# Repacking the output-projection and mixing weights in the shared weight ring, and loading the first expert's slabs earlier

A Trainium2 kernel in raw Bass, reviewed for correctness before it was run.

## The reference

~~~python
import jax, jax.numpy as jnp
from jax import lax
import numpy as np
D_MODEL = 1024
BATCH = 1
SEQ = 512
DEPTH = 1
HEAD_DIM = 64
NSA_HEADS = 8
NSA_KV_GROUPS = 2
FOX_HEADS = 8
ROT_DIM = HEAD_DIM // 4
ROPE_THETA = 500000.0
CMP_BLOCK = 32
CMP_STRIDE = 16
SEL_BLOCK = 64
N_SEL = 8
WINDOW = 512
Q_BLOCK = 128
N_EXPERTS = 32
TOP_K = 4
D_FF = D_MODEL
SWIGLU_ALPHA = 1.702
SWIGLU_LIMIT = 7.0
MOE_BLOCK = 128
NORM_EPS = 1e-6
NEG = -1e30
FORCE_BONUS = 1e4
NSA_Q = NSA_HEADS * HEAD_DIM
NSA_KV = NSA_KV_GROUPS * HEAD_DIM
NSA_GATE = NSA_HEADS * 3
FOX_W = FOX_HEADS * HEAD_DIM
IN_SIZES = [NSA_Q, NSA_KV, NSA_KV, NSA_KV, NSA_KV, NSA_KV, NSA_KV, NSA_GATE, FOX_W, FOX_W, FOX_W, FOX_HEADS, D_MODEL, D_MODEL]
IN_COLS = sum(IN_SIZES)
IN_SPLITS = [int(v) for v in np.cumsum(IN_SIZES)[:-1]]
kernel_name = 'hybrid_nsa_fox_moe_block'
def rms_norm(x, g):
    xf = x.astype(jnp.float32)
    y = xf * lax.rsqrt(jnp.mean(xf * xf, axis=-1, keepdims=True) + NORM_EPS)
    return (y * g.astype(jnp.float32)).astype(x.dtype)
def masked_softmax(logits, mask):
    l = jnp.where(mask, logits.astype(jnp.float32), NEG)
    return jnp.where(mask, jax.nn.softmax(l, axis=-1), 0.0)
def partial_rope(x, positions):
    freqs = ROPE_THETA ** (-jnp.arange(0, ROT_DIM, 2, dtype=jnp.float32) / ROT_DIM)
    ang = positions.astype(jnp.float32)[..., None] * freqs
    cos, sin = jnp.cos(ang)[:, :, None, :], jnp.sin(ang)[:, :, None, :]
    xr = x[..., :ROT_DIM].astype(jnp.float32)
    x1, x2 = xr[..., :ROT_DIM // 2], xr[..., ROT_DIM // 2:]
    rot = jnp.concatenate([x1 * cos - x2 * sin, x2 * cos + x1 * sin], axis=-1)
    return jnp.concatenate([rot.astype(x.dtype), x[..., ROT_DIM:]], axis=-1)
def compress_blocks(kv, pos_emb, w1, w2):
    B, S, G, DH = kv.shape
    n_c = (S - CMP_BLOCK) // CMP_STRIDE + 1
    idx = np.arange(n_c)[:, None] * CMP_STRIDE + np.arange(CMP_BLOCK)[None, :]
    blk = kv[:, idx] + pos_emb[None, None, :, None, :]
    blk = jnp.moveaxis(blk, 3, 2).reshape(B, n_c, G, CMP_BLOCK * DH)
    return jax.nn.gelu(blk @ w1) @ w2
def nsa_mixer(q, k_c, v_c, k_s, v_s, k_w, v_w, gate_logits, positions, cmp_pos_emb, cmp_w1, cmp_w2):
    B, S = q.shape[:2]
    G, HPG, DH = NSA_KV_GROUPS, NSA_HEADS // NSA_KV_GROUPS, HEAD_DIM
    scale = DH ** -0.5
    n_q = S // Q_BLOCK
    q = q.reshape(B, S, NSA_HEADS, DH)
    k_c, v_c, k_s, v_s, k_w, v_w = [a.reshape(B, S, G, DH) for a in (k_c, v_c, k_s, v_s, k_w, v_w)]
    t = jnp.arange(S)
    kcmp = compress_blocks(k_c, cmp_pos_emb[0], cmp_w1[0], cmp_w2[0])
    vcmp = compress_blocks(v_c, cmp_pos_emb[1], cmp_w1[1], cmp_w2[1])
    n_c = kcmp.shape[1]
    cmp_end = jnp.arange(n_c) * CMP_STRIDE + CMP_BLOCK - 1
    cmp_mask = cmp_end[None, :] <= t[:, None]
    qg = q.reshape(B, S, G, HPG, DH)
    logits = jnp.einsum('bsghd,bcgd->bghsc', qg, kcmp) * scale
    p_cmp = masked_softmax(logits, cmp_mask)
    o_c = jnp.einsum('bghsc,bcgd->bsghd', p_cmp.astype(vcmp.dtype), vcmp).reshape(B, S, NSA_HEADS, DH)
    n_sb = S // SEL_BLOCK
    n_sel = min(N_SEL, n_sb)
    ci = np.arange(n_c)[:, None] * CMP_STRIDE
    sj = np.arange(n_sb)[None, :] * SEL_BLOCK
    overlap = jnp.asarray(((ci < sj + SEL_BLOCK) & (ci + CMP_BLOCK > sj)).astype(np.float32))
    imp = jnp.einsum('bghsc,cj->bgsj', p_cmp, overlap)
    blk_id = jnp.arange(n_sb)[None, :]
    cur = (t // SEL_BLOCK)[:, None]
    valid = blk_id * SEL_BLOCK <= t[:, None]
    forced = (blk_id == 0) | (blk_id == cur) | (blk_id == cur - 1)
    score = jnp.where(forced, imp + FORCE_BONUS, jnp.where(valid, imp, NEG))
    _, sel_idx = lax.top_k(score, n_sel)
    q_r = partial_rope(q, positions).reshape(B, S, G, HPG, DH)
    k_s = partial_rope(k_s, positions)
    k_w = partial_rope(k_w, positions)
    q_blk = jnp.moveaxis(q_r.reshape(B, n_q, Q_BLOCK, G, HPG, DH), 1, 0)
    ks_blk = k_s.reshape(B, n_sb, SEL_BLOCK, G, DH).transpose(0, 3, 1, 2, 4)
    vs_blk = v_s.reshape(B, n_sb, SEL_BLOCK, G, DH).transpose(0, 3, 1, 2, 4)
    idx_blk = jnp.moveaxis(sel_idx.reshape(B, G, n_q, Q_BLOCK, n_sel), 2, 0)
    bi = jnp.arange(B)[:, None, None, None]
    gi = jnp.arange(G)[None, :, None, None]
    def sel_step(args):
        qb, ib, i = args
        tq = i * Q_BLOCK + jnp.arange(Q_BLOCK)
        kg = ks_blk[bi, gi, ib]
        vg = vs_blk[bi, gi, ib]
        lg = jnp.einsum('bqghd,bgqnkd->bgqhnk', qb, kg) * scale
        kpos = ib[..., None] * SEL_BLOCK + jnp.arange(SEL_BLOCK)
        mask = (kpos <= tq[:, None, None])[:, :, :, None].reshape(B, G, Q_BLOCK, 1, n_sel * SEL_BLOCK)
        p = masked_softmax(lg.reshape(B, G, Q_BLOCK, HPG, n_sel * SEL_BLOCK), mask)
        p = p.reshape(B, G, Q_BLOCK, HPG, n_sel, SEL_BLOCK).astype(vg.dtype)
        return jnp.einsum('bgqhnk,bgqnkd->bqghd', p, vg)
    o_s = lax.map(sel_step, (q_blk, idx_blk, jnp.arange(n_q)))
    o_s = jnp.moveaxis(o_s, 0, 1).reshape(B, S, NSA_HEADS, DH)
    kw_pad = jnp.pad(k_w, ((0, 0), (WINDOW, 0), (0, 0), (0, 0)))
    vw_pad = jnp.pad(v_w, ((0, 0), (WINDOW, 0), (0, 0), (0, 0)))
    def win_step(args):
        qb, i = args
        start = i * Q_BLOCK
        kb = lax.dynamic_slice_in_dim(kw_pad, start, WINDOW + Q_BLOCK, axis=1)
        vb = lax.dynamic_slice_in_dim(vw_pad, start, WINDOW + Q_BLOCK, axis=1)
        kpos = start - WINDOW + jnp.arange(WINDOW + Q_BLOCK)
        tq = start + jnp.arange(Q_BLOCK)
        mask = (kpos[None, :] <= tq[:, None]) & (kpos[None, :] > tq[:, None] - WINDOW) & (kpos[None, :] >= 0)
        lg = jnp.einsum('bqghd,bkgd->bgqhk', qb, kb) * scale
        p = masked_softmax(lg, mask[:, None, :]).astype(vb.dtype)
        return jnp.einsum('bgqhk,bkgd->bqghd', p, vb)
    o_w = lax.map(win_step, (q_blk, jnp.arange(n_q)))
    o_w = jnp.moveaxis(o_w, 0, 1).reshape(B, S, NSA_HEADS, DH)
    g = jax.nn.sigmoid(gate_logits.reshape(B, S, NSA_HEADS, 3)).astype(q.dtype)
    o = g[..., 0:1] * o_c + g[..., 1:2] * o_s + g[..., 2:3] * o_w
    return o.reshape(B, S, NSA_HEADS * DH)
def fox_mixer(q, k, v, f_logit, f_bias):
    B, S = q.shape[:2]
    H, DH = FOX_HEADS, HEAD_DIM
    scale = DH ** -0.5
    n_q = S // Q_BLOCK
    q, k, v = [a.reshape(B, S, H, DH) for a in (q, k, v)]
    log_f = jax.nn.log_sigmoid(f_logit.astype(jnp.float32) + f_bias.astype(jnp.float32))
    c = lax.cumsum(log_f, axis=1).transpose(0, 2, 1)
    q_blk = jnp.moveaxis(q.reshape(B, n_q, Q_BLOCK, H, DH), 1, 0)
    c_blk = jnp.moveaxis(c.reshape(B, H, n_q, Q_BLOCK), 2, 0)
    kpos = jnp.arange(S)
    def step(args):
        qb, cq, i = args
        tq = i * Q_BLOCK + jnp.arange(Q_BLOCK)
        lg = jnp.einsum('bqhd,bshd->bhqs', qb, k).astype(jnp.float32) * scale + (cq[..., None] - c[:, :, None, :])
        p = masked_softmax(lg, kpos[None, :] <= tq[:, None]).astype(v.dtype)
        return jnp.einsum('bhqs,bshd->bqhd', p, v)
    o = lax.map(step, (q_blk, c_blk, jnp.arange(n_q)))
    return jnp.moveaxis(o, 0, 1).reshape(B, S, H * DH)
def moe(h, router_w, router_b, w1, b1, w2, b2):
    B, S, D = h.shape
    T = B * S
    xt = h.reshape(T, D)
    logits = (xt @ router_w + router_b).astype(jnp.float32)
    top_v, top_i = lax.top_k(logits, TOP_K)
    gate = jax.nn.softmax(top_v, axis=-1)
    A = T * TOP_K
    flat_e = top_i.reshape(A)
    flat_tok = jnp.repeat(jnp.arange(T, dtype=jnp.int32), TOP_K)
    flat_w = gate.reshape(A)
    order = jnp.argsort(flat_e, stable=True)
    se, stok, sw = flat_e[order], flat_tok[order], flat_w[order]
    counts = jnp.zeros((N_EXPERTS,), jnp.int32).at[flat_e].add(1)
    padded = (counts + MOE_BLOCK - 1) // MOE_BLOCK * MOE_BLOCK
    start = jnp.cumsum(counts) - counts
    pend = jnp.cumsum(padded)
    pstart = pend - padded
    dest = pstart[se] + jnp.arange(A, dtype=jnp.int32) - start[se]
    nb = -(-A // MOE_BLOCK) + N_EXPERTS
    buf_tok = jnp.full((nb * MOE_BLOCK,), T, jnp.int32).at[dest].set(stok)
    buf_w = jnp.zeros((nb * MOE_BLOCK,), jnp.float32).at[dest].set(sw)
    blk_e = jnp.minimum(jnp.searchsorted(pend, jnp.arange(nb, dtype=jnp.int32) * MOE_BLOCK, side='right'), N_EXPERTS - 1)
    xin = jnp.concatenate([xt, jnp.zeros((1, D), xt.dtype)], axis=0)[buf_tok].reshape(nb, MOE_BLOCK, D)
    def expert_block(args):
        xb, e = args
        hc = xb @ w1[e] + b1[e]
        gt = jnp.minimum(hc[:, :D_FF], SWIGLU_LIMIT)
        up = jnp.clip(hc[:, D_FF:], -SWIGLU_LIMIT, SWIGLU_LIMIT)
        glu = gt * jax.nn.sigmoid(SWIGLU_ALPHA * gt)
        return ((up + 1.0) * glu) @ w2[e] + b2[e]
    y = lax.map(expert_block, (xin, blk_e)).reshape(nb * MOE_BLOCK, D)
    y = y * buf_w[:, None].astype(y.dtype)
    out = jnp.zeros((T + 1, D), y.dtype).at[buf_tok].add(y)[:T]
    return out.reshape(B, S, D)
def setup_inputs(seed: int = 0) -> dict:
    key = jax.random.key(seed)
    ks = jax.random.split(key, 20)
    L, D, E, F = DEPTH, D_MODEL, N_EXPERTS, D_FF
    nrm = lambda k, shape: jax.random.normal(k, shape, jnp.float32)
    return {
        'x': nrm(ks[0], (BATCH, SEQ, D)),
        'positions': jax.random.randint(ks[1], (BATCH, 1), 0, 1024, jnp.int32) + jnp.arange(SEQ, dtype=jnp.int32)[None, :],
        'norm1_g': 1.0 + 0.02 * nrm(ks[2], (L, D)),
        'w_in': nrm(ks[3], (L, D, IN_COLS)) * D ** -0.5,
        'cmp_pos_emb': 0.1 * nrm(ks[4], (L, 2, CMP_BLOCK, HEAD_DIM)),
        'cmp_w1': nrm(ks[5], (L, 2, CMP_BLOCK * HEAD_DIM, HEAD_DIM)) * (CMP_BLOCK * HEAD_DIM) ** -0.5,
        'cmp_w2': nrm(ks[6], (L, 2, HEAD_DIM, HEAD_DIM)) * HEAD_DIM ** -0.5,
        'fox_f_bias': 2.0 + 0.5 * nrm(ks[7], (L, FOX_HEADS)),
        'w_proj_nsa': nrm(ks[8], (L, NSA_Q, D)) * NSA_Q ** -0.5,
        'w_proj_fox': nrm(ks[9], (L, FOX_W, D)) * FOX_W ** -0.5,
        'w_out': nrm(ks[10], (L, D, D)) * D ** -0.5,
        'norm2_g': 1.0 + 0.02 * nrm(ks[11], (L, D)),
        'router_w': nrm(ks[12], (L, D, E)) * D ** -0.5,
        'router_b': 0.01 * nrm(ks[13], (L, E)),
        'expert_w1': nrm(ks[14], (L, E, D, 2 * F)) * D ** -0.5,
        'expert_b1': 0.01 * nrm(ks[15], (L, E, 2 * F)),
        'expert_w2': nrm(ks[16], (L, E, F, D)) * F ** -0.5,
        'expert_b2': 0.01 * nrm(ks[17], (L, E, D)),
        'norm_f_g': 1.0 + 0.02 * nrm(ks[18], (D,)),
    }
def reference(x, positions, norm1_g, w_in, cmp_pos_emb, cmp_w1, cmp_w2, fox_f_bias, w_proj_nsa, w_proj_fox, w_out, norm2_g, router_w, router_b, expert_w1, expert_b1, expert_w2, expert_b2, norm_f_g):
    for l in range(DEPTH):
        h = rms_norm(x, norm1_g[l])
        (nq, nkc, nvc, nks, nvs, nkw, nvw, ngate, fq, fk, fv, ff, gate_nsa, gate_fox) = jnp.split(h @ w_in[l], IN_SPLITS, axis=-1)
        o_nsa = nsa_mixer(nq, nkc, nvc, nks, nvs, nkw, nvw, ngate, positions, cmp_pos_emb[l], cmp_w1[l], cmp_w2[l])
        o_fox = fox_mixer(fq, fk, fv, ff, fox_f_bias[l])
        mixed = jax.nn.sigmoid(gate_nsa) * (o_nsa @ w_proj_nsa[l]) + jax.nn.sigmoid(gate_fox) * (o_fox @ w_proj_fox[l])
        x = x + mixed @ w_out[l]
        x = x + moe(rms_norm(x, norm2_g[l]), router_w[l], router_b[l], expert_w1[l], expert_b1[l], expert_w2[l], expert_b2[l])
    return rms_norm(x, norm_f_g)
_drawn_inputs = setup_inputs
def setup_inputs(seed=0):
    import zlib
    import numpy as np
    out = dict(_drawn_inputs(seed))
    spreads = {}
    factors = {'expert_b1': 8.0, 'expert_b2': 8.0, 'norm_f_g': 2.908}
    for name, (base, spread) in spreads.items():
        noise = np.random.default_rng([zlib.crc32(name.encode()), seed]).standard_normal(out[name].shape)
        drawn = base * np.exp(spread * noise) if base else spread * noise
        out[name] = __import__('jax').numpy.asarray(drawn.astype(out[name].dtype))
    for name, factor in factors.items():
        out[name] = (out[name] * factor).astype(out[name].dtype)
    return out
~~~

## The kernel before

This version passed the check below.

Parts that the change does not touch are left out, as marked.

~~~python
from contextlib import ExitStack
import numpy as np
import concourse.bass as bass
from concourse import mybir
F32 = mybir.dt.float32
BF16 = mybir.dt.bfloat16
F16 = mybir.dt.float16
I32 = mybir.dt.int32
ALU = mybir.AluOpType
ACT = mybir.ActivationFunctionType
AX = mybir.AxisListType
P = 128
S = 512
D = 1024
NT = S // P
NK = D // P
DH = 64
NH = 8
G = 2
HPG = NH // G
CB, CS = 32, 16
NC = (S - CB) // CS + 1
ROT = DH // 4
E = 32
TOPK = 4
F = D
TG = 32
NG = 3
CAP = NG * TG
MAX_EXTRA = (TOPK * S - 1) // (CAP + 1)
NX = 24
EPS = 1e-6
UNPLACED = 1024.0
PIECE = 2048.0
HOT_PARTS = ((0, 4), (4, 16), (16, E))
NEG = -1e30
SCALE = DH ** -0.5
ALPHA, LIMIT = 1.702, 7.0
SIZES = [NH * DH] + [G * DH] * 6 + [NH * 3] + [NH * DH] * 3 + [NH, D, D]
(C_Q, C_KC, C_VC, C_KS, C_VS, C_KW, C_VW, C_GATE, C_FQ, C_FK, C_FV, C_FF, C_GN, C_GF) = [
    int(v) for v in np.cumsum([0] + SIZES[:-1])]
N_SMALL = C_FQ - C_KC + NH
N_VW = P + NH * 3 + NH
NCP = 32
P_OFF = {3: 0, 2: 512, 0: 896, 1: 1024}
P_LEN = 1280
PT_OFF = {0: 0, 1: 4, 3: 7, 2: 8}
PT_FILLS = [[(0, 0), (0, 1), (0, 2), (0, 3)], [(1, 1), (1, 2), (1, 3), (3, 3)], [(2, 2), (2, 3)]]
SCORE_ORDER = [(1, 1), (0, 3), (1, 3), (0, 0), (0, 2), (1, 0), (1, 2), (0, 1)]
MAGIC = 1.5 * 2.0 ** 23
TWO_PI = 2 * np.pi
# ... lines 52 to 66 left out
PAIRS = NH // 2
PRE = (["hT%d" % c for c in range(NK)] + ["kc", "vc", "ks", "kw", "vs", "vw0", "vw1", "gn0", "gf0", "swks", "swkw",
       "ffT", "gn1", "gf1", "hkv", "cq", "gn2", "gf2", "kcmp", "vcmp", "q", "gn3", "gf3", "swq"])
BANKS = 8
SHARED, O_BANK, W0, W1 = 2, 5, 6, 7
NSA_BODY = [("cmp", W1), ("q", W0), ("gn", W1), ("pc", W0), ("swq", W0), ("gf", W0)]
NSA_LAST = [("cmp", W1), ("fq", W0), ("fk", W1), ("pc", W0), ("fv", W0)]
FOX_BODY = [("fq", W0), ("fk", W1), ("fv", W0)]
FOX_LAST = [("gn", W0), ("gf", W1)]
GATES_PRE = NK - PAIRS
class Fills:
    def __init__(self, start, names, i=0):
        self.bank = dict(names)
        self.at = {}
        self.per = {W0: 0, W1: 0}
        for n, b in names:
            self.at[n] = start[b] + self.per[b]
            self.per[b] += 1
        self.i = i
    def __call__(self, name):
        b = self.bank[name]
        return b, self.at[name] + self.i * self.per[b]
class PreFills:
    def __call__(self, name):
# ... lines 91 to 94 left out
N_NSA = {b: sum(n % BANKS == b for n in range(len(PRE))) for b in (W0, W1)}
N_NSA_LAST = later(N_NSA, NSA_BODY, PAIRS - 1)
N_FOX = later(N_NSA_LAST, NSA_LAST, 1)
N_FOX_LAST = later(N_FOX, FOX_BODY, PAIRS - 1)
N_WORK = later(N_FOX_LAST, FOX_LAST, 1)
DVE_NSA = 27
DVE_FOX = 9
def hybrid_block(nc, x, positions, norm1_g, w_in, cmp_pos_emb, cmp_w1, cmp_w2, fox_f_bias, w_proj_nsa,
                 w_proj_fox, w_out, norm2_g, router_w, router_b, expert_w1, expert_b1, expert_w2,
                 expert_b2, norm_f_g, rope_freqs, out):
    with ExitStack() as ctx:
        def sb(name, shape, dt=F32):
            return ctx.enter_context(nc.sbuf_tensor(name, shape, dt))
        def sem(name):
            return ctx.enter_context(nc.semaphore(name))
        x_v = x[0].rearrange("(t p) d -> p t d", p=P)
        w_in_v = w_in[0].rearrange("(c p) n -> p c n", p=P)
        w_out_v = w_out[0].rearrange("(c p) n -> p c n", p=P)
        out_v = out[0].rearrange("(t p) d -> p t d", p=P)
        decay_d = nc.dram_tensor("decay", (2, NH, S), F32, kind="Internal").ap()
        ring = sb("ring", [P, 12, 2048])
        stage = ring[:, 6:12, :].rearrange("p a b -> p (a b)")
        ring_f = ring[:, 0:6, :].rearrange("p a b -> p (a b)")
        w_gate = [[ring_f[:, 1024 * (2 * b + n):1024 * (2 * b + n + 1)].rearrange("p (c n) -> p c n", c=NK)
                   for n in range(2)] for b in range(2)]
        gate_raw = ring_f[:, 4096:4096 + NK * 2 * S].rearrange("p (c n s) -> p c n s", c=NK, n=2)
        def staged(at, *dims):
            n = int(np.prod(dims))
            v = stage[:, at:at + n]
            return v.rearrange("p (a b) -> p a b", a=dims[0]) if len(dims) == 2 else v.rearrange(
                "p (a b c) -> p a b c", a=dims[0], b=dims[1])
        w_small = staged(0, NK, N_SMALL)
        o1 = NK * N_SMALL
        w_q = staged(o1, NK, P)
        o2 = o1 + NK * P
        w_c1 = staged(o2, 2, 16, DH)
        w_c2 = staged(o2 + 2 * 16 * DH, 2, DH)
        pos_c = staged(o2 + 2 * 16 * DH + 2 * DH, 2, 16)
        w_fox = staged(0, 3, NK, P)
        xs = sb("xs", [P, NT, D])
        hT = sb("hT", [P, NK, S])
# ... lines 136 to 183 left out
        c_query = lf[:, 1, :, :]
        hid = pcT[:, 0:3 * G * NC].rearrange("p (m g c) -> p m g c", m=3, g=G)
        hbias = sb("hbias", [P, 1])
        freq = sb("freq", [P, 1])
        ang = oT_nsa[:, :, :]
        ps = ctx.enter_context(nc.psum_tensor("ps", [P, 8, 512], F32))
        o_bank = ps[:, O_BANK, :]
        def work(b):
            return ps[:, b, :]
        def scores(h, t):
            bank, at = {3: (3 * h, 0), 2: (3 * h + 1, 0), 0: (3 * h + 1, 384), 1: (SHARED, 2 * P * h)}[t]
            return ps[:, bank, at:at + P * (t + 1)]
        def turned_at(h, k):
            return ps[:, SHARED, 2 * P * h:2 * P * (h + 1)] if k == 2 else ps[:, 3 * h + k, :]
        rows_loaded = [sem("rows_loaded%d" % t) for t in range(NT)]
        small_loaded = sem("small_loaded")
        pos_loaded = sem("pos_loaded")
        w_kv_loaded = sem("w_kv_loaded")
        w_small_loaded = sem("w_small_loaded")
        w_cmp_loaded = sem("w_cmp_loaded")
        w_q_loaded = sem("w_q_loaded")
        w_gate_loaded = [sem("w_gate_loaded%d" % b) for b in range(2)]
        w_fqk_loaded = sem("w_fqk_loaded")
        w_fv_loaded = sem("w_fv_loaded")
        decay_stored = sem("decay_stored")
        decay_rows = sem("decay_rows")
        consts = sem("consts")
        act_step = sem("act_step")
        dve_step = sem("dve_step")
        pool_step = sem("pool_step")
        pe_took, pool_took, dve_took = sem("pe_took"), sem("pool_took"), sem("dve_took")
        squares = sem("squares")
        root = sem("root")
        power = sem("power")
        mean_sq = sem("mean_sq")
        x_normed = sem("x_normed")
        work_full = [sem("work_full%d" % b) for b in range(BANKS)]
        work_free = [sem("work_free%d" % b) for b in range(BANKS)]
        angles = sem("angles")
        sines = sem("sines")
        raw_k_ready = sem("raw_k_ready")
        pool_rope = sem("pool_rope")
        rope_done = sem("rope_done")
        arg_ready = sem("arg_ready")
        func_ready = sem("func_ready")
        lf_ready = sem("lf_ready")
        decay_ready = sem("decay_ready")
        hid_ready = sem("hid_ready")
        cmp_ready = sem("cmp_ready")
        q_ready = sem("q_ready")
        scores_ready = sem("scores_ready")
        normed_lo = sem("normed_lo")
        max_ready = sem("max_ready")
        probs_ready = sem("probs_ready")
        turned_ready = sem("turned_ready")
        weights_ready = sem("weights_ready")
        normed = sem("normed")
        pT_ready = sem("pT_ready")
        pT_free = sem("pT_free")
        cmp_shifted = sem("cmp_shifted")
        cmp_exp = sem("cmp_exp")
        cmp_weighted = sem("cmp_weighted")
        cmp_masked = sem("cmp_masked")
        pT_hi_ready = sem("pT_hi_ready")
        decay_of_ready = sem("decay_of_ready")
        o_free = sem("o_free")
        fox_qk_ready = sem("fox_qk_ready")
        fox_v_ready = sem("fox_v_ready")
        table_d = nc.dram_tensor("table", (S + 1, D), F32, kind="Internal").ap()
        x2_d = nc.dram_tensor("x2", (S + 1 + CAP, D), F32, kind="Internal").ap()
        w_mix = [{"pn": staged(3072 * (b + 1) + 2048, PAIRS, P), "pf": staged(3072 * (b + 1) + 2560, PAIRS, P)}
                 for b in range(2)]
        w_o = [stage[:, at:at + D] for at in (9728, 10752, 3072, 4096, 6144, 7168, 0, 1024)]
        hT_f = hT[:, :, :].rearrange("p a s -> p (a s)")
        b_raw = [ring_f[0:E, 0:2 * F], hT_f[0:E, 0:D]]
        b_mid = [ring_f[0:E, 2 * F:3 * F].bitcast(BF16), hT_f[0:E, D:D + D // 2].bitcast(BF16)]
        qk_f = qk[:, :, :].rearrange("p a s -> p (a s)")
        gate_sig = [qk[:, 2 * b:2 * b + 2, :] for b in range(2)]
        bias = pT_f[0:3 * E, 1024:1024 + 3 * D // 2].bitcast(BF16)
        b_cols = (slice(0, 2 * F), slice(2 * F, 3 * F))
        pick = pT_f[0:3 * E, 0:E * TG // 2].bitcast(BF16).rearrange("p (e m) -> p e m", e=E)
        pick_up, pick_down = (pT_f[0:3 * E, 512 + TG * n:512 + TG * (n + 1)].bitcast(BF16)
                              .rearrange("p (b m) -> p b m", b=2) for n in range(2))
        xn2 = hT_f.rearrange("p (t d) -> p t d", t=NT)
        x2T = [oT_fox[:, b, :].rearrange("p (c m) -> p c m", c=4) for b in range(2)]
        junk = oT_nsa[:, 0, :]
        one_hot = qk_f[:, 0:E * CAP // 2].bitcast(F16).rearrange("p (e s) -> p e s", e=E)
        w_r = v_sel[:, :, :].rearrange("p a b -> p (a b)")[:, 0:NK * E].rearrange("p (c e) -> p c e", c=NK)
        rt = [kk[:, g, :].rearrange("p (a t e) -> p a t e", a=4, t=NT) for kk in (kT_sel_all, kT_win_all) for g in range(G)]
        logit, over, tied, run, chosen_at, expd = (rt[n // 4][:, n % 4] for n in range(6))
        chosen = chosen_at.rearrange("p t e -> p (t e)").bitcast(F16)[:, 0:NT * E].rearrange("p (t e) -> p t e", t=NT)
        hot, prod, placed_at = (rt[2][:, n] for n in range(3))
        value = v_sel[:, :, :].rearrange("p a b -> p (a b)")[:, NK * E:2 * NK * E].bitcast(F16).rearrange(
            "p (t e v) -> p t e v", t=NT, v=4)
        no_value = rt[3][:, 3].rearrange("p t e -> p (t e)")[:, 0:2 * E].bitcast(F16)
        slot_no = rt[3][:, 2].rearrange("p t e -> p (t e)")[:, 0:CAP]
        r_bias, one_e = (rt[3][:, 0, n, :] for n in range(2))
        cum, many, one_row, count = (rt[3][:, 1, n, :] for n in range(4))
        earlier, ones = (v_win[:, n, :].bitcast(F16)[:, 0:P] for n in range(2))
        small2 = v_win[:, 2, :]
        top8 = small2[:, 0:32].rearrange("p (t m) -> p t m", t=NT)
        ov_at, ov_row, ov_pad, ov_split = (small2[:, 32 + 4 * n:36 + 4 * n] for n in range(4))
        now_gate, pad_of = small2[:, 48:50], small2[0:CAP, 50:51]
        ss2, rs2, tmp3, tmp4, n_over, r_sum = (small2[:, 96 + 4 * n:100 + 4 * n] for n in range(6))
        minus_half = rt[3][:, 0, 3, 20:21]
        ss_half = rt[3][:, 0, 3, 8:8 + 2 * NT]
        g2 = small2[:, 120:128]
        idx = v_win[:, 3, :].bitcast(I32)
        idx_x, idx_half, idx_quarter = (idx[:, E * n:E * n + E] for n in range(3))
        now_x, now_half, now_quarter = ([idx[:, 3 * E + 2 * n + b:3 * E + 2 * n + b + 1] for b in range(2)] for n in range(3))
        half_of, quarter_of = v_win[:, 3, 108:109], v_win[:, 3, 109:110]
        extra = v_fox[0:1, 3, :].bitcast(I32)
        row_of, row_pad = v_fox[0:CAP, 0, 0:2 * E].rearrange("p (v e) -> p v e", v=2), v_fox[0:CAP, 0, 2 * E:3 * E]
        gate_y = v_fox[:, 1, 0:2 * E].rearrange("p (n e) -> p n e", n=2)
        split = v_fox[0:CAP, 2, :].rearrange("p (e v) -> p e v", v=4)
        zero_sb = hT_f[0:CAP, 3 * D:4 * D]
        ov = [mix_f[:, 1024 * n:1024 * n + NX * E].rearrange("p (o e) -> p o e", o=NX) for n in range(2)]
        ov_o, ov_e, ov_s = (cmp_neg[:, :, :, :].rearrange("p a b c -> p (a b c)")[:, NX * n:NX * n + NX] for n in range(3))
        def halves(v):
            return [v[:, 1024 * n:1024 * n + 1024] for n in range(v.shape[1] // 1024)]
        oTn_f = oT_nsa[:, :, :].rearrange("p a s -> p (a s)")
        oTf_f = oT_fox[:, :, :].rearrange("p a s -> p (a s)")
        xg = halves(oTn_f)
        xT = [v[:, 0:NK * CAP].rearrange("p (c m) -> p c m", c=NK) for v in halves(oTf_f)]
        gT = [v[:, 0:2 * NG * P].rearrange("p (g m) -> p g m", g=2 * NG) for v in halves(hT_f[:, 0:2048])]
        yb = [v[:, 0:768] for v in halves(hT_f[:, 2048:4096])]
        gt_b, up_b, sg_b, act_b = (v[:, 0:NG * 256].rearrange("p (g n) -> p g n", g=NG) for v in halves(mix_f))
        y_in = [ring[:, 2 * t:2 * t + 2, :].rearrange("p a b -> p (a b)").rearrange("p (k d) -> p k d", k=TOPK)
                for t in range(NT)]
        gf_b = xs[:, 0, :]
        hc_g, hc_u = ps[:, 0:NG, 0:256], ps[:, 0:NG, 256:512]
        y_ps = ps[:, 4:6, :].rearrange("p a b -> p (a b)")[:, 0:768]
        x2_half = x2_d.rearrange("a (h d) -> (a h) d", h=2)
        x2_quarter = x2_d.rearrange("a (h d) -> (a h) d", h=4)
        def turned_x2(u, c, end):
            return ps[:, 5 if u == 2 * NT - 1 and c >= 2 else u, c * P:end * P]
        def routed(t, n):
            return ps[:, 2 * t, n * E:(n + 1) * E]
        def table_of(e, end):
            return ps[0:CAP, 0 if end <= HOT_PARTS[0][1] else 1, 4 * e:4 * end].rearrange("p (e v) -> p e v", v=4)
        def late_of(e, end):
            return ps[0:CAP, 5, 3 * e:3 * end].rearrange("p (e v) -> p e v", v=3)
        b_up = mask[:, :]
        def up_slab(c, j):
            return ring[:, c, :].rearrange("p (n j m) -> p n j m", n=2, j=4)[:, :, j, :]
        w_mix_loaded = [sem("w_mix_loaded%d" % b) for b in range(2)]
        w_o_loaded = sem("w_o_loaded")
        b_loaded = sem("b_loaded")
        router_loaded = sem("router_loaded")
# ... lines 333 to 335 left out
        mix_used = sem("mix_used")
        out_full = sem("out_full")
        x2_ready = sem("x2_ready")
        rs2_ready = sem("rs2_ready")
# ... lines 340 to 392 left out
        pick_down_ready = sem("pick_down_ready")
        ov_pick = sem("ov_pick")
        b_up_ready = sem("b_up_ready")
        block = ctx.enter_context(nc.Block())
        @block.sync
        def _(sp):
            for t in range(NT):
                sp.dma_start(xs[:, t, :], x_v[:, t, :]).then_inc(rows_loaded[t], 16)
            sp.dma_start(w_small[:, :, 0:2 * P], w_in_v[:, :, C_KC:C_KC + 2 * P]).then_inc(w_kv_loaded, 16)
            sp.dma_start(g1[:, :], norm1_g[0].rearrange("(c p) -> p c", p=P), allow_slow_non_contiguous=True).then_inc(small_loaded, 16)
            sp.dma_start(w_small[:, :, 2 * P:C_FQ - C_KC], w_in_v[:, :, C_KC + 2 * P:C_FQ]).then_inc(w_small_loaded, 16)
            sp.dma_start(w_small[:, :, C_FQ - C_KC:], w_in_v[:, :, C_FF:C_GN]).then_inc(w_small_loaded, 16)
            sp.dma_start(f_bias[:, :], fox_f_bias[0:1, :].partition_broadcast(P)).then_inc(pos_loaded, 16)
            for g in range(G):
                sp.dma_start(freq[DH * g:DH * (g + 1), :], rope_freqs[:, :]).then_inc(pos_loaded, 16)
            sp.dma_start(pos_i, positions[0:1, :].partition_broadcast(P)).then_inc(pos_loaded, 16)
            for j in range(2):
                sp.dma_start(w_c1[:, j, :, :], cmp_w1[0, j].rearrange("(l p) h -> p l h", p=P)).then_inc(w_cmp_loaded, 16)
                sp.dma_start(w_c2[DH * j:DH * (j + 1), j, :], cmp_w2[0, j]).then_inc(w_cmp_loaded, 16)
                sp.dma_start(pos_c[:, j, :], cmp_pos_emb[0, j].rearrange("(l two) d -> (two d) l", two=2),
                             allow_slow_non_contiguous=True)\
                  .then_inc(w_cmp_loaded, 16)
            def load_q(i):
                for a in range(G):
                    sp.dma_start(w_q[:, :, a * DH:(a + 1) * DH],
                                 w_in_v[:, :, bass.ds(C_Q + a * HPG * DH + i * DH, DH)]).then_inc(w_q_loaded, 16)
            def load_gate(c, b):
                for n, at in enumerate((C_GN, C_GF)):
                    sp.dma_start(w_gate[b][n], w_in_v[:, :, bass.ds(at + P * c, P)]).then_inc(w_gate_loaded[b], 16)
            load_gate(0, 0)
            load_q(0)
            load_gate(1, 1)
            for c in range(2, GATES_PRE + 1):
                b, n = PreFills()("gf%d" % (c - 2))
                sp.wait_ge(work_full[b], n + 1)
                load_gate(c, c % 2)
            b, n = PreFills()("q")
            sp.wait_ge(work_full[b], n + 1)
            load_q(1)
            b, n = PreFills()("gf3")
            sp.wait_ge(work_full[b], n + 1)
            load_gate(NK - 1, 1)
            with sp.Fori(0, PAIRS - 2) as i:
                b, n = Fills(N_NSA, NSA_BODY, i)("q")
                sp.wait_ge(work_full[b], n + 1)
                load_q(i + 2)
                b, n = Fills(N_NSA, NSA_BODY, i)("gf")
                sp.wait_ge(work_full[b], n + 1)
                load_gate(i + GATES_PRE + 1, 0)
            def load_fox(j, part):
                at = (C_FQ, C_FK, C_FV)[part]
                sp.dma_start(w_fox[:, part, :, :], w_in_v[:, :, bass.ds(at + P * j, P)])\
                  .then_inc(w_fv_loaded if part == 2 else w_fqk_loaded, 16)
            def load_decay(j):
                for h in range(2):
                    sp.dma_start(decay_k[h], decay_d[1, bass.ds(2 * j + h, 1), :].partition_broadcast(P)).then_inc(decay_rows, 16)
            for part in range(3):
                load_fox(0, part)
            sp.wait_ge(decay_ready, 1)
            sp.dma_start(decay_d[1], decay[:, 1, :]).then_inc(decay_stored, 16)
            sp.wait_ge(decay_stored, 16)
            load_decay(0)
            def next_fox(fills, j):
                for part, name in enumerate(("fq", "fk", "fv")):
                    b, n = fills(name)
                    sp.wait_ge(work_full[b], n + 1)
                    load_fox(j, part)
            next_fox(Fills(N_NSA_LAST, NSA_LAST), 1)
            sp.wait_ge(decay_of_ready, 1)
            load_decay(1)
            for k in range(6):
                sp.dma_start(w_o[k], w_out_v[:, k, :]).then_inc(w_o_loaded, 16)
            sp.dma_start(w_r, router_w[0].rearrange("(c p) e -> p c e", p=P)).then_inc(router_loaded, 16)
            sp.dma_start(b_raw[0], expert_b1[0]).then_inc(b_loaded, 16)
            with sp.Fori(0, PAIRS - 2) as j:
                next_fox(Fills(N_FOX, FOX_BODY, j), j + 2)
                sp.wait_ge(decay_of_ready, j + 2)
                load_decay(j + 2)
            b, n = Fills(N_FOX, FOX_BODY, PAIRS - 2)("fv")
            sp.wait_ge(work_full[b], n + 1)
            for k in range(6, NK):
                sp.dma_start(w_o[k], w_out_v[:, k, :]).then_inc(w_o_loaded, 16)
            sp.wait_ge(decay_rows, 32 * PAIRS)
            def load_mix(c, b):
                w, s = w_mix[b], w_mix_loaded[b]
                for a in range(G):
                    src = w_proj_nsa[0].rearrange("(a i d) n -> a d i n", a=G, d=DH)[a]
                    sp.dma_start(w["pn"][a * DH:(a + 1) * DH, :, :], src[:, :, bass.ds(P * c, P)]).then_inc(s, 16)
                src = w_proj_fox[0].rearrange("(k p) n -> p k n", p=P)
                sp.dma_start(w["pf"][:, :, :], src[:, :, bass.ds(P * c, P)]).then_inc(s, 16)
            for b in range(2):
                load_mix(b, b)
            b, n = Fills(N_FOX_LAST, FOX_LAST)("gf")
            sp.wait_ge(work_full[b], n + 1)
            sp.dma_start(b_raw[1], expert_b2[0]).then_inc(b_loaded, 16)
            with sp.Fori(0, NK // 2 - 1) as i:
                for b in range(2):
                    sp.wait_ge(mix_full, 2 * i + b + 1)
                    load_mix(2 * i + b + 2, b)
            sp.wait_ge(consts2, 5)
            sp.dma_start(g2, norm2_g[0].rearrange("(c p) -> p c", p=P), allow_slow_non_contiguous=True)\
              .then_inc(router_loaded, 16)
            sp.dma_start(r_bias, router_b[0:1, :].partition_broadcast(P)).then_inc(router_loaded, 16)
            sp.dma_start(table_d[S:S + 1, :], zero_sb[0:1, :]).then_inc(table_stored, 16)
            sp.dma_start(x2_d[S + 1:, :], zero_sb).then_inc(x2_stored, 16)
            def load_slab(e, c):
                if c < NK:
                    src = expert_w1[0].rearrange("e (c p) n -> e p c n", p=P)
                    src = src[bass.ds(e, 1), :, c, :] if not isinstance(e, int) else src[e:e + 1, :, c, :]
                    src = src.rearrange("e p n -> (e p) n")
                    dst = ring[:, c, :]
                else:
                    src = expert_w2[0].rearrange("e (s k p) n -> e p s k n", p=P, k=2)
                    src = src[bass.ds(e, 1), :, c - NK, :, :] if not isinstance(e, int) else src[e:e + 1, :, c - NK, :, :]
                    src = src.rearrange("e p k n -> (e p) k n")
                    dst = ring[:, c, :].rearrange("p (k n) -> p k n", k=2)
                sp.dma_start(dst, src).then_inc(slab_loaded[c], 16)
            def store_table(t):
                sp.wait_ge(x_normed, NT + t + 1)
                sp.dma_start(table_d[t * P:(t + 1) * P, :], xn2[:, t, :]).then_inc(table_stored, 16)
            def store_x2(t):
                sp.wait_ge(x2_ready, 2 * t + 2)
                sp.dma_start(x2_d[1 + t * P:1 + (t + 1) * P, :], xs[:, t, :]).then_inc(x2_stored, 16)
            sp.wait_ge(bias_ready, 4)
            for c in range(2):
                load_slab(0, c)
            sp.wait_ge(mix_sig, NK)
            for c in range(2, 6):
                load_slab(0, c)
            for t in range(NT - 1):
                store_x2(t)
                store_table(t)
            store_table(NT - 1)
            for c in range(6, NK):
                load_slab(0, c)
            sp.wait_ge(xg_loaded[0], 16)
            store_x2(NT - 1)
            for c in range(NK, 12):
                load_slab(0, c)
            def load_w1(e):
                for c in range(NK):
                    sp.wait_ge(w1_used, NK * (e - 1) + c + 1)
                    load_slab(e, c)
            def load_w2(e):
                for s in range(4):
                    sp.wait_ge(w2_used, 4 * (e - 1) + s + 1)
                    load_slab(e, NK + s)
            load_w1(1)
            with sp.Fori(1, E - 1) as e:
                load_w1(e + 1)
                load_w2(e)
            load_w2(E - 1)
            sp.wait_ge(x2_stored, 16 * (NT + 1))
            sp.dma_start(gf_b, norm_f_g.unsqueeze(0).partition_broadcast(P)).then_inc(pos_loaded, 16)
            sp.wait_ge(extra_ready, 1)
            total = sp.value_load(extra[0:1, NX:NX + 1], min_val=0, max_val=MAX_EXTRA)
            with sp.Fori(0, MAX_EXTRA) as o:
                with sp.If(total > o):
                    e = sp.value_load(extra[0:1, bass.ds(o, 1)], min_val=0, max_val=E - 1)
                    sp.wait_ge(w2_used, 4 * E)
                    sp.wait_ge(ov_act, 2 * o + 2)
                    sp.sem_inc(sp_took, 1)
                    for c in range(NK):
                        src = expert_w1[0].rearrange("e (c p) n -> e p c n", p=P)[bass.ds(e, 1), :, c, :]
                        sp.dma_start(ring[:, c, :], src.rearrange("e p n -> (e p) n")).then_inc(ov_w, 16)
                    for c in range(4):
                        src = expert_w2[0].rearrange("e (s k p) n -> e p s k n", p=P, k=2)[bass.ds(e, 1), :, c, :, :]
                        sp.dma_start(ring[:, NK + c, :].rearrange("p (k n) -> p k n", k=2),
                                     src.rearrange("e p k n -> (e p) k n")).then_inc(ov_w, 16)
                    sp.wait_ge(ov_y, 32 * o + 32)
                    sp.sem_inc(sp_took, 1)
            for b in range(2):
                sp.wait_ge(y_stored[b], 32 * E // 2)
            for t in range(NT):
                sp.dma_start(y_in[t][:, 0, :], x2_d[1 + t * P:1 + (t + 1) * P, :]).then_inc(rows_loaded[t], 16)
            for t in range(NT):
                sp.wait_ge(result, t + 1)
                sp.dma_start(out_v[:, t, :], y_in[t][:, 1, :]).then_inc(stored, 16)
            sp.wait_ge(stored, 16 * NT)
        @block.gpsimd
        def _(pool):
            step = Steps(pool, pool_step)
            def take(semaphore, value):
                pool.wait_ge(semaphore, value)
                pool.sem_inc(pool_took, 1)
            step.link(pool.memset(ident[:, :], 0.0))
            pool.affine_select(out=ident[:, :], in_=ident[:, :], compare_op=ALU.not_equal, fill=1.0, base=0,
                               pattern=[[-1, P]], channel_multiplier=1).then_inc(consts, 1)
            step.link(pool.memset(hbias[:, :], -0.5))
            step.link(pool.memset(mask[:, :], 0.0))
            tri = mask[:, S - P:S]
            pool.affine_select(out=tri, in_=tri, compare_op=ALU.is_ge, fill=NEG, base=0,
                               pattern=[[-1, P]], channel_multiplier=1).then_inc(consts, 1)
            step.link(pool.memset(swap[:, :], 0.0))
            half = ROT // 2
            for g in range(G):
                lo, hi = (swap[:, DH * g + half * k:DH * g + half * (k + 1)] for k in range(2))
                step.link(pool.affine_select(out=lo, in_=lo, compare_op=ALU.not_equal, fill=-1.0,
                                             base=-half - DH * g, pattern=[[-1, half]], channel_multiplier=1))
                ins = pool.affine_select(out=hi, in_=hi, compare_op=ALU.not_equal, fill=1.0,
                                         base=-DH * g, pattern=[[-1, half]], channel_multiplier=1)
                if g:
                    ins.then_inc(consts, 1)
                else:
                    step.link(ins)
            for t in range(NT):
                pool.wait_ge(mean_sq, t + 1)
                pool.tensor_tensor(tmp1[:, t:t + 1], ss1[:, t:t + 1], hbias[:, :], ALU.pow).then_inc(power, 1)
# ... lines 601 to 762 left out
        def _(act):
            def evacuated(fills, name, ops):
                b, n = fills(name)
                act.wait_ge(work_full[b], n + 1)
                for out_ap, at, *scale in ops:
                    src = at(work(b))
                    last = act.activation(out_ap, src, ACT.Copy, scale=scale[0] if scale else 1.0)
                last.then_inc(work_free[b], 1)
# ... lines 771 to 999 left out
        def _(pe):
# ... lines 1001 to 1018 left out
            def first_hT(c):
                pe.wait_ge(work_free[c], 1)
                return hT[:, c, :]
            def small(at, n):
                return lambda c: w_small[:, c, at - C_KC:at - C_KC + n]
            pe.wait_ge(w_kv_loaded, 16)
            for name, at in (("kc", C_KC), ("vc", C_VC), ("ks", C_KS), ("kw", C_KW)):
                if name == "ks":
                    pe.wait_ge(w_small_loaded, 32)
                w, full = bank(pre, name)
                matmuls(w, small(at, P), first_hT if name == "kc" else lambda c: hT[:, c, :], NK).then_inc(full, 1)
            for name, src, n, tiles in (("vs", small(C_VS, P), P, range(NT)), ("vw0", small(C_VW, N_VW), N_VW, (0, 1)),
                                        ("vw1", small(C_VW, N_VW), N_VW, (2, 3))):
# ... lines 1032 to 1110 left out
            def valued(u, v, first, last):
                for n, kt in enumerate((0, 1, 3, 2)):
                    if n < 2:
                        pe.wait_ge(pT_hi_ready, 2 * u + n + 1)
                    if kt != 3:
                        pe.wait_ge(pT_ready, 3 * u + kt + 1)
                    at = PT_OFF[kt] * P
                    for h in range(2):
                        ins = pe.matmul(o_bank[h * DH:(h + 1) * DH, kt * P:S], v[:, kt, h * DH:(h + 1) * DH],
                                        pT[:, h, at:at + S - kt * P], start=(first and n == 0), stop=(last and n == 3))
                ins.then_inc(pT_free, 1)
            for b in range(BANKS):
# ... lines 1123 to 1235 left out
            with pe.Fori(0, NK // 2) as i:
                for b in range(2):
                    w = w_mix[b]
                    pe.wait_ge(w_mix_loaded[b], 48 * i + 48)
                    pe.wait_ge(mix_free, 2 * i + b + 1)
                    matmuls(ps[:, 4 * b + 2, :], lambda c: w["pn"][:, c, :], lambda c: oT_nsa[:, c, :], PAIRS)
                    matmuls(ps[:, 4 * b + 3, :], lambda c: w["pf"][:, c, :], lambda c: oT_fox[:, c, :], PAIRS)\
                        .then_inc(mix_full, 1)
            pe.wait_ge(mix_free, 2 + NK)
            pe.wait_ge(mix_used, 2 + NK)
            pe.wait_ge(w_o_loaded, 16 * NK)
            def turn_x2(u):
                t, n = u // 2, u % 2
# ... lines 1249 to 1291 left out
            def spread_rows(bank_, first, n, rows):
                for at in range(2):
                    for q in range(4):
                        g = q // 2 if at == 0 else 2
                        ins = pe.matmul(ps[TG * q:TG * q + TG, bank_, first + at * n:first + (at + 1) * n],
                                        ident[0:CAP, TG * g:TG * g + TG], rows, start=True, stop=True, tile_position=(0, TG * q))
                return ins
            for u in range(2 * NT):
                t, n = u // 2, u % 2
                for k in range(NK):
                    ins = pe.matmul(ps[:, u, :], mixT[:, k, t * P:(t + 1) * P], w_o[k][:, n * 512:(n + 1) * 512],
                                    start=(k == 0), stop=(k == NK - 1))
                    if k == NK - 1:
                        ins.then_inc(out_full, 1)
                    if u and k == 1:
                        turn_x2(u - 1)
# ... lines 1308 to 1346 left out
            def down(b, loaded, used):
# ... lines 1348 to 1354 left out
                for c in range(NK):
# ... lines 1356 to 1358 left out
                    for q in range(4):
                        at = h * D + (q % 2) * 512
                        pe.matmul(ps[TG * q:TG * q + TG, 4, :], gT[b][:, 2 * (q // 2) + h, TG * j:TG * j + TG],
                                  ring[:, NK + j, at:at + 512], start=False, stop=(c == NK - 1), tile_position=(0, TG * q))
                    for q in range(4):
                        at = h * D + q * 256
                        ins = pe.matmul(ps[TG * q:TG * q + TG, 5, 0:256], gT[b][:, 4 + h, TG * j:TG * j + TG],
                                        ring[:, NK + j, at:at + 256], start=False, stop=(c == NK - 1),
                                        tile_position=(0, TG * q))
                    if h:
# ... lines 1369 to 1451 left out
        def _(dve):
# ... lines 1453 to 1677 left out
            def add_x(u):
                t, n = u // 2, u % 2
                dve.wait_ge(out_full, u + 1)
                sl = xs[:, t, n * 512:(n + 1) * 512]
                dve.tensor_tensor(sl, sl, ps[:, u, :], ALU.add).then_inc(x2_ready, 1)
# ... lines 1683 to 1790 left out
            def after_first():
                dve.wait_ge(table_full, NT + 4)
                at = [ps[:, 4, E * n:E * (n + 1)] for n in range(4)]
                slot_rows(idx_half, idx_quarter, at[0], at[2], idx_ready)
                for n in range(2):
                    dve.tensor_copy(gate_y[:, n, :], at[2 * n + 1]).then_inc(idx_ready, 1)
            def count_extra():
                step.link(dve.tensor_scalar(many, count, float(CAP), None, ALU.is_gt))
# ... lines 1799 to 1935 left out
_INS = ["x", "positions", "norm1_g", "w_in", "cmp_pos_emb", "cmp_w1", "cmp_w2", "fox_f_bias", "w_proj_nsa",
        "w_proj_fox", "w_out", "norm2_g", "router_w", "router_b", "expert_w1", "expert_b1", "expert_w2",
        "expert_b2", "norm_f_g"]
def kernel(**inputs):
# ... lines 1940 to 1944 left out
    freqs[:ROT, 0] = np.tile(500000.0 ** (-np.arange(0, ROT, 2) / ROT), 2).astype(np.float32)
    arrays["rope_freqs"] = freqs
    args = [nc.dram_tensor("in_" + n, a.shape, mybir.dt.from_np(a.dtype), kind="ExternalInput").ap()
            for n, a in arrays.items()]
    out = nc.dram_tensor("out_0", (1, S, D), F32, kind="ExternalOutput").ap()
# ... lines 1950 to 1953 left out
~~~

## The change

The mixing weights move into ring row 6, over the finished forget-attention weights. The eight output-projection blocks become one contiguous run in rows 8 to 11, all loaded at the start of the forget-attention phase. Rows 6 and 7 are then free of output-projection weights, so the first expert's up-projection slabs 6 and 7 can follow slabs 2 to 5 directly. The first down-projection slab is requested as soon as the last output-projection matmul has been counted, so the expert phase starts with more weights on chip.

~~~diff
--- before.py
+++ after.py
@@ -250,11 +250,10 @@
         fox_qk_ready = sem("fox_qk_ready")
         fox_v_ready = sem("fox_v_ready")
         table_d = nc.dram_tensor("table", (S + 1, D), F32, kind="Internal").ap()
         x2_d = nc.dram_tensor("x2", (S + 1 + CAP, D), F32, kind="Internal").ap()
-        w_mix = [{"pn": staged(3072 * (b + 1) + 2048, PAIRS, P), "pf": staged(3072 * (b + 1) + 2560, PAIRS, P)}
-                 for b in range(2)]
-        w_o = [stage[:, at:at + D] for at in (9728, 10752, 3072, 4096, 6144, 7168, 0, 1024)]
+        w_mix = [{"pn": staged(1024 * b, PAIRS, P), "pf": staged(1024 * b + 512, PAIRS, P)} for b in range(2)]
+        w_o = [stage[:, 4096 + D * k:4096 + D * (k + 1)] for k in range(NK)]
         hT_f = hT[:, :, :].rearrange("p a s -> p (a s)")
         b_raw = [ring_f[0:E, 0:2 * F], hT_f[0:E, 0:D]]
         b_mid = [ring_f[0:E, 2 * F:3 * F].bitcast(BF16), hT_f[0:E, D:D + D // 2].bitcast(BF16)]
         qk_f = qk[:, :, :].rearrange("p a s -> p (a s)")
@@ -459,9 +458,9 @@
                     load_fox(j, part)
             next_fox(Fills(N_NSA_LAST, NSA_LAST), 1)
             sp.wait_ge(decay_of_ready, 1)
             load_decay(1)
-            for k in range(6):
+            for k in range(NK):
                 sp.dma_start(w_o[k], w_out_v[:, k, :]).then_inc(w_o_loaded, 16)
             sp.dma_start(w_r, router_w[0].rearrange("(c p) e -> p c e", p=P)).then_inc(router_loaded, 16)
             sp.dma_start(b_raw[0], expert_b1[0]).then_inc(b_loaded, 16)
             with sp.Fori(0, PAIRS - 2) as j:
@@ -469,10 +468,8 @@
                 sp.wait_ge(decay_of_ready, j + 2)
                 load_decay(j + 2)
             b, n = Fills(N_FOX, FOX_BODY, PAIRS - 2)("fv")
             sp.wait_ge(work_full[b], n + 1)
-            for k in range(6, NK):
-                sp.dma_start(w_o[k], w_out_v[:, k, :]).then_inc(w_o_loaded, 16)
             sp.wait_ge(decay_rows, 32 * PAIRS)
             def load_mix(c, b):
                 w, s = w_mix[b], w_mix_loaded[b]
                 for a in range(G):
@@ -516,19 +513,19 @@
             sp.wait_ge(bias_ready, 4)
             for c in range(2):
                 load_slab(0, c)
             sp.wait_ge(mix_sig, NK)
-            for c in range(2, 6):
+            for c in range(2, NK):
                 load_slab(0, c)
             for t in range(NT - 1):
                 store_x2(t)
                 store_table(t)
+            sp.wait_ge(out_full, 2 * NT)
+            load_slab(0, NK)
             store_table(NT - 1)
-            for c in range(6, NK):
-                load_slab(0, c)
             sp.wait_ge(xg_loaded[0], 16)
             store_x2(NT - 1)
-            for c in range(NK, 12):
+            for c in range(NK + 1, 12):
                 load_slab(0, c)
             def load_w1(e):
                 for c in range(NK):
                     sp.wait_ge(w1_used, NK * (e - 1) + c + 1)
~~~

## The check

The check is the build for the chip, then a run in the instruction-level simulator with its race detector on. The run must end, and the outputs must be finite and agree with the reference within bounds. The ways it can end:

A. it passes
B. a data race: two accesses to the same memory (SBUF, PSUM or DRAM) that nothing orders, a PSUM bank conflict among them
C. a semaphore race: a wait that different increments can meet, or an increment or clear that is not ordered with a wait and can change what the wait sees
D. deadlock or hang: instructions wait on each other for ever, whether the build finds the cycle, the simulator stops, or the run times out
E. NaN or inf turns up in an output or on the way
F. wrong values: finite, but they differ from the reference by more than the check allows
G. a read of memory that was never written or still holds another tile's data, or an access out of bounds
H. the build refuses the kernel: no space, an operand or instruction that the hardware rules do not allow, or a check of the builder such as low-precision accumulation
I. the chip stops the program with an error

## The review, before the run

**Address map.** `stage` is ring rows 6 to 11, 12288 columns per partition.
- `w_mix[0]` is now 0..1024 and `w_mix[1]` is 1024..2048, which together fill ring row 6.
- `w_o[k]` is 4096+1024k, which fills rows 8 to 11 and ends exactly at 12288.
- Row 7 (2048..4096) holds only the tail of `w_fox` (0..3072).
- Shapes are unchanged and nothing goes out of bounds.

**Early load of all `w_o`.** Blocks 0 to 5 now cover old `w_small` (to 6400), `w_q` (to 7424), `w_c1` (to 9472), `w_c2` and `pos_c` (to 9632). The loads follow `next_fox(Fills(N_NSA_LAST, NSA_LAST), 1)` and `decay_of_ready`. PE reaches those fills after its last `q`, `hkv`, `kcmp` and `vcmp` fills. The old layout already overwrote parts of `w_small`, `w_q` and `w_c1` at this point. `w_fox` ends at 3072, below 4096, so it is not touched. Safe in the visible code. A buffer declared in the omitted lines could sit in the former gaps at 9216..9728 or 11776..12288, but nothing shown suggests one.

**First `load_mix`.** It overwrites `w_fox`. SP first waits for `Fills(N_FOX, FOX_BODY, PAIRS - 2)("fv")`, the fill of the last pair, so PE has finished all of `w_fox`. Safe.

**Reloads of `w_mix`.** `load_mix(2 * i + b + 2, b)` follows `mix_full >= 2 * i + b + 1`. Chunk c+2 replaces chunk c only after its matmuls. Safe. The largest `mix_full` value SP ever waits for is 6, at i=2, b=1.

**Counts.** `w_o_loaded` still gets 8 × 16 = 128, matching `16 * NK`. `out_full` gets one increment per u, eight in all, matching `2 * NT`. Slabs 0 to 11 are each loaded once.

**Rows 8 to 11.** `sp.wait_ge(out_full, 2 * NT)` covers every PE read of `w_o` before slab 8. Slabs 9 to 11 come later in the same stream. Safe. PE needs none of these slabs to reach that count, and the earlier stores depend on rows 0 to 2 only, so there is no cycle.

**Row 6 is the least trusted place.** `for c in range(2, NK): load_slab(0, c)` now writes row 6 with only `sp.wait_ge(mix_sig, NK)` in front of it. Before the change that wait guarded rows 2 to 5, which hold `gate_raw`. The count fits the sigmoid that reads `gate_raw` into the two-deep `gate_sig`.

A sigmoid for chunk c needs its `gate_sig` buffer back from chunk c-2. It does not need chunk c's projection matmuls. The eighth `mix_sig` therefore shows at most that chunk 5 was consumed, which is `mix_full` 6.

PE may still have these reads ahead of it:
- chunk 6: `w_mix[0]`, columns 0..1024 of row 6;
- chunk 7: `w_mix[1]`, columns 1024..2048 of row 6.

No wait on `mix_full` 7 or 8, `mix_used` 10 or `out_full` stands between that line and slab 6. The DMA writes 2048 columns over both buffers, so its write is unordered with those PE reads.

The `load_mix` DMAs for chunks 6 and 7 write the same bytes, and SP never waits for their completion. The Trainium skill's "DMA: Bandwidth & Descriptors" says that sharing a queue or engine does not order two DMAs' writes; the completion semaphore does. The write-after-write pair is therefore open as well.

`consts2` 5 and `bias_ready` 4 are waited on earlier. They would help only if their producers ran after the whole mixing loop. In that case the later `mix_sig` wait and the separate early load of slabs 0 and 1 would serve no purpose.

In the old code slabs 6 and 7 came after `store_table(NT - 1)`, whose `x_normed` value follows the output projection. That ordering is gone for row 6. Row 7 has no mixing or output weights left, so slab 7 is fine.

**Timing and numerics.** Slab 6 queues behind four 1 MiB slabs, so the data may well land late enough to be right. A detector that works on ordering reports the pair anyway. The arithmetic is unchanged.

Chances: A 13%, B 80%, C 1%, D 1%, E 1%, F 2%, G 1%, H 1%, I 0%.

Forecast: B

## The result

The version failed with a data race.

~~~text
RaceCondition: Single-core race (core 0)
WRITE(ring) without proper synchronization with prior op READ(ring) which is PE instruction #1079, but this WRITE is only synchronized with PE instructions through #1078. The current op is SDMA packets on HWDGE queue of SP (qSPDynamicHW) engines 0,1,2,3,4,5,6,7,8,9,10,11,12,13,14,15 (#108 on engine 0).
Prior Instruction I-2630 :  PE Matmult wait:S[mix_free]>=R[PE_tmp_2627] out=[dt.float32@ps_set+1024:[[4096, 128], [1, 512]]] in=[dt.float32@oT_nsa_set:[[2048, 128], [1, 512]], dt.float32@ring_set+12288:[[24576, 128], [1, 128]]] start_tensor_calc=True stop_tensor_calc=False tile_size=(128, 128) tile_position=(0, 0) 
Current Instruction I-277 :  SP DMACopy out=[dt.float32@ring_set+12288:[[24576, 128], [1, 2048]]] in=[dt.float32@in_expert_w1_set+1572864:[[2048, 128], [1, 2048]]] queue=qSPDynamicHW mode=Copy oob_is_err=True cce_op=AluOpType.bypass single_packet=False ant_dge_precooked=True  update:S[slab_loaded6]+=16
~~~

## The repair

A later version passed the same check. Against the failing version:

~~~diff
--- before.py
+++ after.py
@@ -508,19 +508,22 @@
                 sp.wait_ge(x_normed, NT + t + 1)
                 sp.dma_start(table_d[t * P:(t + 1) * P, :], xn2[:, t, :]).then_inc(table_stored, 16)
             def store_x2(t):
                 sp.wait_ge(x2_ready, 2 * t + 2)
                 sp.dma_start(x2_d[1 + t * P:1 + (t + 1) * P, :], xs[:, t, :]).then_inc(x2_stored, 16)
             sp.wait_ge(bias_ready, 4)
             for c in range(2):
                 load_slab(0, c)
             sp.wait_ge(mix_sig, NK)
-            for c in range(2, NK):
+            for c in range(2, 6):
+                load_slab(0, c)
+            sp.wait_ge(mix_full, NK)
+            for c in range(6, NK):
                 load_slab(0, c)
             for t in range(NT - 1):
                 store_x2(t)
                 store_table(t)
             sp.wait_ge(out_full, 2 * NT)
             load_slab(0, NK)
             store_table(NT - 1)
             sp.wait_ge(xg_loaded[0], 16)
             store_x2(NT - 1)
~~~

## Why

**The fault.** Two edits together cause it. The first moves the mixing weights: `w_mix = [{"pn": staged(1024 * b, PAIRS, P), "pf": staged(1024 * b + 512, PAIRS, P)} for b in range(2)]`. `stage` starts at ring row 6, so the two buffers fill columns 0..2048 of it, which is the whole of row 6. The old buffers started at 5120 and 8192, in rows 8 and 10.

The second edit widens the early load to `for c in range(2, NK): load_slab(0, c)`. Slab 6 writes all 2048 columns of row 6. It now has only `sp.wait_ge(mix_sig, NK)` directly in front of it. Before the change it came after `store_table(NT - 1)`, and row 6 held no mixing weights.

**Reading the message.** The write goes to `ring_set+12288`, and 12288 = 6 × 2048, which is row 6. Its source offset 1572864 is 6 × 128 × 2048, which is chunk 6 of expert 0's `expert_w1`. Its semaphore is `slab_loaded6`.

The read is a matmul with weights at `ring_set+12288`, 128 columns wide, `start_tensor_calc=True`, moving operand `oT_nsa`, output at `ps_set+1024`, which is bank 2. That is the k = 0 matmul on `w_mix[0]["pn"]` into `ps[:, 4 * b + 2, :]` with b = 0.

**Which trip.** SP's visible waits on `mix_full` are in `with sp.Fori(0, NK // 2 - 1) as i`, so i is 0, 1 or 2. The largest value is 2 × 2 + 1 + 1 = 6, which is the end of chunk 5. The next matmul in PE's code is the first of chunk 6 (i = 3, b = 0), and it has exactly the reported operands. This fits "only synchronized with PE instructions through #1078" against a read at #1079.

So `mix_sig >= 8` added no ordering past chunk 5. It guards rows 2 to 5, which hold `gate_raw` (4096 to 12288 of `ring_f`). It says nothing of PE's reads of row 6 for chunks 6 and 7.

**The repair.** The curing lines are the split at 6 and `sp.wait_ge(mix_full, NK)` before slab 6. Each chunk's last matmul carries `.then_inc(mix_full, 1)`, and the loop runs 4 × 2 = 8 chunks, so the value 8 means all PE reads of both buffers have finished. This orders the write itself and does not merely silence the detector.

It also orders slab 6 after the last `load_mix` DMAs. PE reads chunk 6 or 7 only after `pe.wait_ge(w_mix_loaded[b], 48 * i + 48)`, which counts three DMAs of 16 per chunk. No cycle arose in the run that passed; by that line SP has already issued every `load_mix`.

Slab 7 also moved behind the new wait. By the address map row 7 holds only the tail of `w_fox`, whose last fill was waited for earlier, so only slab 6 needs the wait. A version holding slab 6 alone was not run.

The contiguous `w_o`, its single early load, `sp.wait_ge(out_full, 2 * NT)` and the early `load_slab(0, NK)` have nothing to do with the fault. They remain in the version that passed.

**Not settled.** The lines that increment `mix_sig` are left out, so its exact bound is inferred. The tool reported one pair only. The chunk 7 reads and the write-after-write against `load_mix` were open by the same argument but were not reported. Whether any value came out wrong is not shown.

## On a chip

The hazard is real on a chip: the DMA for slab 6 could overwrite mixing weights that PE has yet to read, or collide with the last `load_mix` writes, and the mixed output, or expert 0's weights where a late `load_mix` write lands over the slab, would then be silently wrong. Whether it would do so in practice depends on timing that no run shows, since slab 6 is issued behind four 1 MiB slabs. This rests on the code and on the Trainium skill's "DMA: Bandwidth & Descriptors", which says that a shared engine or queue does not order two DMAs and that the ordering a kernel author has is the completion semaphore.

## The review in hindsight

The review was right in letter, place and mechanism. The deciding step was to carry the new addresses over to the DMA that writes the same row: "`for c in range(2, NK): load_slab(0, c)` now writes row 6 with only `sp.wait_ge(mix_sig, NK)` in front of it."

It also put a number on what SP knows: "The largest `mix_full` value SP ever waits for is 6, at i=2, b=1." From the matching bound on `mix_sig`, through the two-deep `gate_sig`, it listed "chunk 6: `w_mix[0]`" as the first read left open, and the tool named a read of exactly that buffer.

One step was softer. It set aside `consts2` and `bias_ready` by arguing that the later wait would otherwise "serve no purpose", which is a guess from purpose and not an ordering proof. Their producers are in lines left out, and the tool's "only synchronized with PE instructions through #1078" bears the guess out.

## What to carry to other kernels

When a buffer moves to a new address and a load is hoisted in the same change, take each wait left in front of the hoisted write and ask which reader it proves finished. A wait that guards other bytes, as `mix_sig` guards `gate_raw` in rows 2 to 5, need not cover the new tenant. Compare the largest value the writer waits for before that write with the total the reader produces: 6 against 8 here left two chunks of reads unordered. Check, for each reader, that what the write waits for proves its last reading instruction complete, as the increment attached to that instruction does; on PE, whose matmuls complete in program order, this covers the earlier reads, and with them the DMAs whose full count PE itself waited for.
